# A change to a kernel

A Trainium2 kernel in raw Bass. Each change is traced through the code before it is run; then its result is given, and at the end why.

## The inputs

From the reference program:

~~~python
D_MODEL = 1024
BATCH = 1
SEQ = 256
DEPTH = 2
D_MIX = D_MODEL
HG_WIDTH = D_MIX // 2
HG_HEAD_DIM = 128
HG_HEADS = HG_WIDTH // HG_HEAD_DIM
HG_CHUNK = 64
NSA_WIDTH = D_MIX - HG_WIDTH
NSA_HEAD_DIM = 64
NSA_HEADS = NSA_WIDTH // NSA_HEAD_DIM
NSA_KV_GROUPS = 2
NSA_HPG = NSA_HEADS // NSA_KV_GROUPS
CMP_BLOCK = 32
CMP_STRIDE = 16
CMP_HIDDEN = 128
SLC_BLOCK = 64
SLC_TOPK = 16
SLC_LOCAL = 2
WINDOW = 512
Q_BLOCK = 64
N_BUCKETS = 32
MAX_DISTANCE = 128
D_FF = ((8 * D_MODEL // 3 + 255) // 256) * 256
ALPHA = (2.0 * DEPTH) ** 0.25
BETA = (8.0 * DEPTH) ** -0.25
KV_W = NSA_KV_GROUPS * NSA_HEAD_DIM
SPLIT_SIZES = (HG_WIDTH, HG_WIDTH, HG_WIDTH, HG_WIDTH, NSA_WIDTH, KV_W, KV_W, KV_W, KV_W, KV_W, KV_W, 3 * NSA_HEADS)
D_IN = sum(SPLIT_SIZES)
NEG = -1e30
BIG = 1e9
N_HEADS = 16
HEAD_DIM = 64
A_HEADS = 8
B_HEADS = 8
MOBA_BLOCK = 256
MOBA_TOPK = 3
MOBA_Q_CHUNK = 64
IDX_HEADS = 16
IDX_DIM = 64
DSA_TOPK_MAX = 256
DSA_Q_CHUNK = 128
REL_BUCKETS = 32
D_FF_2 = 2816
def setup_inputs(seed=0):
    out = dict(first_inputs(seed))
    for name, value in second_inputs(seed + 1).items():
        if name != "x":
            out[name + "_2"] = value
    return out
def setup_inputs(seed=0):
    import zlib
    import numpy as np
    out = dict(_drawn_inputs(seed))
    spreads = {}
    factors = {'hg_norm_w': 5.1,
     'cmp_pos_k': 33.812,
     'cmp_pos_v': 7.783,
     'rel_bias': 3.712,
     'idx_k_norm_2': 3.413,
     'ffn_norm_2': 2.725,
     'conv_b_2': 2.748,
     'final_norm_2': 8.002}
    for name, (base, spread) in spreads.items():
        noise = np.random.default_rng([zlib.crc32(name.encode()), seed]).standard_normal(out[name].shape)
        drawn = base * np.exp(spread * noise) if base else spread * noise
        out[name] = jnp.asarray(drawn.astype(out[name].dtype))
    for name, factor in factors.items():
        out[name] = (out[name] * factor).astype(out[name].dtype)
    return out
~~~

## The kernel

This version passes the check below. Parts that the changes do not touch are left out, as marked.

~~~python
from contextlib import ExitStack
import numpy as np
import concourse.bass as bass
from concourse import mybir
ALU = mybir.AluOpType
ACT = mybir.ActivationFunctionType
AX_X = mybir.AxisListType.X
F32 = mybir.dt.float32
F32R = mybir.dt.float32r
U8 = mybir.dt.uint8
P = 128
S = 256
NT = S // P
D = 1024
# ... lines 15 to 18 left out
PIECES = 2 * NT
# ... lines 20 to 29 left out
DH = 64
NC = 15
# ... lines 32 to 37 left out
BUCKETS = 32
BIAS_READS = 6
REV = S + P - 1
CB = 4
CG = (NC + CB - 1) // CB
# ... lines 43 to 48 stand in the diff
def woven(steps):
    out, highs, lows = [], [], []
    for step in steps:
        out.append(step)
        if highs:
            out.append(highs.pop(0))
        if step[0] in ("a", "b", "out") and lows:
            out.append(lows.pop(0))
        name = step[1] if step[0] == "b" else f"out{step[1]}" if step[0] == "out" and step[2:] == (1, 1) else None
        if name is not None:
            out.append(("hi", name, 0))
            highs.append(("hi", name, 1))
            lows += [("lo", name, 0), ("lo", name, 1)]
    return out + highs + lows
def out(r, tt):
# ... lines 64 to 85 stand in the diff
                + [("a", "q0"), ("I", 4), ("b", "q0"), ("I", 5), ("a", "k0"), ("I", 6), ("b", "k0"), ("I", 7)]
                + [("S", 0), ("a", "q1"), ("choose", 0, 4), ("b", "q1"), ("S", 1), ("T", 0)]
                + [("a", "k1"), ("V", 0), ("choose", 0, 4), ("b", "k1"), ("S", 2), ("T", 1)]
                + [("a", "q2"), ("V", 1), ("choose", 1, 4), ("b", "q2"), ("S", 3), ("T", 2)]
                + [("a", "k2"), ("V", 2), ("choose", 1, 4), ("unsel",), ("b", "k2"), ("T", 3)])
    else:
        lead = (halves("q0", "k0")
                + [("S", 0), ("a", "q1"), ("b", "q1"), ("S", 1), ("T", 0)]
                + [("a", "k1"), ("V", 0), ("b", "k1"), ("S", 2), ("T", 1)]
                + [("a", "q2"), ("V", 1), ("b", "q2"), ("S", 3), ("T", 2)]
                + [("a", "k2"), ("V", 2), ("b", "k2"), ("T", 3)])
    return woven([("phase", "tiles")] + lead
                 + [("a", "v2"), ("S", 4), ("V", 3), ("b", "v2"), ("T", 4), ("a", "q3"), ("S", 5), ("V", 4), ("b", "q3")]
                 + [("T", 5), ("a", "k3"), ("V", 5), ("oT", 0), ("b", "k3"), ("a", "v3"), ("S", 6), ("oT", 1), ("b", "v3")]
                 + [("phase", "out")] + out(0, 0) + [("T", 6), ("S", 7)] + out(1, 0) + [("V", 6), ("oT", 2), ("T", 7)]
                 + [("phase", "out1")] + out(0, 1) + [("V", 7)] + out(1, 1) + [("oT", 3)] + out(2, 0))
# ... lines 102 to 108 left out
    for step in plan(l):
# ... lines 110 to 128 left out
def plan_uses(l, closing):
    uses = []
    for step in plan(l):
        kind = step[0]
        if kind == "phase":
            uses.append((None, step[1]))
        elif kind in ("a", "b"):
            if (kind == "b") == closing:
                uses.append(((l, step[1]), "D"))
        elif kind == "hid":
            if step[1:] == ((1, 1) if closing else (0, 0)):
                uses.append(((l, "hid"), "X"))
        elif kind in ("S", "T", "I"):
            uses += [((l, kind, i), kind) for i in pair(step[1])]
        elif kind == "V":
            if step[1] % 2 == 0 and not closing:
                uses.append(((l, "V", step[1] // 2), "V"))
# ... lines 146 to 156 stand in the diff
    "norm": {"N": [0, 1, 2, 3]},
}
def bank_uses(closing=False):
    uses = [(None, "levels"), ((0, "hi0"), "D"), ((0, "hi1"), "D"), (("cmpbias",), "X"), (("biasrow",), "X")]
    for l in range(LAYERS):
        uses += [(None, "levels" if l < 2 else "tiles")] + plan_uses(l, closing) + [(None, "norm")]
        mid, end = norm_after(l)
        uses += behind_norm(mid, [(l, "head", j) for j in range(HEAD)], closing)
        uses += [((l, "up", j), "N") for j in [HEAD] + list(range(HEAD)) + list(range(HEAD + 1, FT))]
        if l < LAYERS - 1:
            uses += behind_norm(4 if end == 3 else end, [(l + 1, name) for name in HEAD_TILES[l + 1]], closing)
    return uses
def bank_slots():
    taken, turn, slots, phase = [0] * 8, {}, {}, None
    for key, kind in bank_uses():
        if key is None:
            phase = kind
            continue
        ring = BANKS[phase][kind]
        at = turn.get(tuple(ring), 0)
        turn[tuple(ring)] = at + 1
        b = ring[at % len(ring)]
# ... lines 179 to 195 stand in the diff
    return first + (second + tiles if closing else tiles + second)
def tail(l, kind):
    last = 3 if kind == "out" else FT // 2 - 1
    return [(l, f"{kind}{j}") for j in range(last - TAIL + 1, last + 1)]
def norm_tail(l, kind):
# ... lines 201 to 203 left out
def turned(key):
    return key is not None and key[1:2] in (("xT",), ("oT",))
def build(nc, a):
    stream = stream_order()
    tile_no = {key: i for i, key in enumerate(stream)}
    full_no = {key: i for i, key in enumerate(k for k, kind in bank_uses(True) if k is not None and kind != "V")}
    slots = bank_slots()
    turned_no = {key: i for i, key in enumerate(k for k, _ in bank_uses() if turned(k))}
    assert len(slots) == len(full_no) + 4 * LAYERS and len(tile_no) == len(stream)
    with ExitStack() as ctx:
        def sb(name, shape, dt=F32):
            return ctx.enter_context(nc.sbuf_tensor(name, shape, dt))
        def sem(name):
            return ctx.enter_context(nc.semaphore(name))
# ... lines 218 to 222 left out
        res = sb("res", [P, NT, D])
# ... lines 224 to 232 left out
        hg_mask = sb("hg_mask", [P, len(HALVES), P], U8)
# ... lines 234 to 252 left out
        gates = sb("gates", [P, NT, 24])
# ... lines 254 to 257 left out
        hid = sb("hid", [P, 30])
# ... lines 259 to 261 left out
        with nc.sbuf_tensor("arena", [P, ARENA], F32) as arena:
# ... lines 263 to 273 left out
            assert used[0] <= ARENA, used
            return arena[:, used[0] - n:used[0]]
        f_t, q_t, k_t, dec0, dec1, lev0, lev1 = [take(D) for _ in range(7)]
        dec, lev = [dec0, dec1], [lev0, lev1]
        b_t = dec1
        mixed = lev0[:, 0:512].rearrange("p (t c) -> p t c", t=NT)
        s_cross = take(512)
        v_hg = take(D).rearrange("p (t c) -> p t c", t=NT)
        g_hg = f_t.rearrange("p (t c) -> p t c", t=NT)
        nq = take(D).rearrange("p (j t) -> p j t", j=4)
        ks2 = take(512).rearrange("p (g t) -> p g t", g=2)
        kw2 = take(512).rearrange("p (g t) -> p g t", g=2)
        v_sw = take(512).rearrange("p (t c) -> p t c", t=NT)
        s_hg = take(D)
        blk = [res[:, i, 512:512 + CMP_KT * 30].rearrange("p (k g n) -> p k g n", k=CMP_KT, g=2) for i in range(2)]
        o_hg = [dec[0][:, 0:512], dec[0][:, 512:1024]]
        o_sq = [dec[1][:, 0:512], dec[1][:, 512:1024]]
        vc8 = res[:, 0, 512:1024].rearrange("p (h d) -> p h d", d=DH)
        cl = res[:, 1, 512:512 + NT * 8 * NC].rearrange("p (t h n) -> p t h n", t=NT, h=8)
        cpT = res[:, 1, 768:768 + 2 * P].rearrange("p (t c) -> p t c", t=NT)
        used[0] = 0
        take(2 * HSLOTS * S)
        h_full = [take(S) for _ in range(2)]
        gate_a = [take(S) for _ in range(2)]
        cval = [take(S) for _ in range(2)]
        cgate = [take(S) for _ in range(2)]
        used[0] += D
        head_rows = [take(2 * S) for _ in range(HEAD)]
# ... lines 302 to 327 left out
        scratch = nc.dram_tensor("bias_rows", (24, REV), F32, kind="Internal").ap()
# ... lines 329 to 341 left out
        bank_full = sem("bank_full")
# ... lines 343 to 362 left out
        diff_done = sem("diff_done")
        decay_done = sem("decay_done")
        level_done = sem("level_done")
        product_done = sem("product_done")
        picked = sem("picked")
# ... lines 368 to 373 stand in the diff
        exp_done = sem("exp_done")
        pv_done = sem("pv_done")
        acc_full = sem("acc_full")
        acc_drained = sem("acc_drained")
        sum_done = sem("sum_done")
# ... lines 379 to 394 left out
        def bank_of(key):
            return bank[:, slots[key][0], :]
        def wait_full(eng, key):
            eng.wait_ge(bank_full, full_no[key] + 1)
        def wait_drained(eng, key):
            eng.wait_ge(bank_drained[slots[key][0]], slots[key][1] + 1)
        def drained(key):
            return bank_drained[slots[key][0]], 1
        def steps(eng, s):
            n = [0]
            def step(ins):
                n[0] += 1
                ins.then_inc(s, 1)
# ... lines 408 to 436 left out
        def split_high(act, i, h):
# ... lines 438 to 444 left out
            act.activation(w_hi[:, i % PARTS, half_tile(h)], raw[:, i % SLOTS, half_tile(h)],
                           ACT.Copy).then_inc(w_hi_done, 1)
# ... lines 447 to 459 left out
        def turned_high(act, key, part):
            wait_full(act, key)
            act.activation(part, bank_of(key).rearrange("p (i t) -> p i t", i=part.shape[1]),
                           ACT.Copy).then_inc(a_hi_done, 1)
        def turned_low(dve, key, part, high):
            dve.wait_ge(a_hi_done, turned_no[key] + X_PARTS + 1)
            dve.tensor_tensor(part, bank_of(key).rearrange("p (i t) -> p i t", i=part.shape[1]), high.bitcast(F32),
                              ALU.subtract).then_inc(*drained(key))
# ... lines 468 to 474 left out
        def bc_mid(ap, n):
            return ap.unsqueeze(1).to_broadcast([ap.shape[0], n, ap.shape[1]])
# ... lines 477 to 484 left out
        def attn_io(l, i):
            half, h = head_of(l, i)
# ... lines 487 to 498 left out
        NLEV = len(HALVES)
        def level_banks(v):
            return bank[:, 4 + 2 * (v % 2):6 + 2 * (v % 2), :].rearrange("p b c -> p (b c)")
# ... lines 502 to 505 left out
        def _(sp):
# ... lines 507 to 525 left out
            for dst, name in ((one_hot_c, "one_hot_c"), (rel_c, "rel_c"), (one_hot[0:BUCKETS, :], "one_hot"),
# ... lines 527 to 529 left out
                sp.dma_start(dst, a[name]).then_inc(start_in, 16)
            load(SLOTS)
            load(SLOTS + 1)
            for dst, name in ((pos[:, :, :, :], "pos"), (head_blocks[:, :], "head_blocks"), (w2[:, :, :], "w2"),
                              (cmp_on[:, :, :], "cmp_on"), (ident[:, :], "ident"), (gnorm[:, :, :], "gnorm"),
                              (idx_norm[:, :], "idx_norm")):
                sp.dma_start(dst, a[name]).then_inc(consts_in, 16)
# ... lines 537 to 542 left out
            for g in range(BIAS_READS):
                heads = slice(g * 24 // BIAS_READS, (g + 1) * 24 // BIAS_READS)
                src = bass.AP(scratch.tensor, heads.start * REV, [[1, P], [REV, 24 // BIAS_READS], [1, S]])
                sp.dma_start(bias_t[:, heads, :], src).then_inc(bias_in, 16)
# ... lines 547 to 554 left out
            for tt in range(NT):
                sp.wait_ge(normed, 8 * PIECES + piece(tt, 1))
                sp.dma_start(a["out"][:, tt, :], res[:, tt, :]).then_inc(out_sem, 16)
# ... lines 558 to 561 left out
        def _(pe):
# ... lines 563 to 567 left out
            def close_bank(ins):
                ins.then_inc(bank_full, 1)
# ... lines 570 to 637 left out
            def level(l, v):
                half = HALVES[v]
                if l * NLEV + v >= 2:
                    pe.wait_ge(picked, l * NLEV + v - 1)
                if v == 0:
# ... lines 643 to 645 left out
                    wait_drained(pe, (l, "hq1"))
                    lhs, rhs = k_t, q_t
                else:
                    pe.wait_ge(level_done, l * (NLEV - 1) + v)
# ... lines 650 to 659 left out
                mm.then_inc(product_done, 1)
            def compress(l, i, part):
                b = open_bank((l, "hid")) if (i, part) == (0, 0) else bank_of((l, "hid"))
                pe.wait_ge(consts_in, CONSTS)
                wait_drained(pe, (l, "kcvc"))
# ... lines 665 to 671 left out
            def compressed(l):
                b = open_bank((l, "kcv"))
                wait_drained(pe, (l, "hid"))
# ... lines 675 to 677 left out
            def compressed_scores(l, odd):
                wait_drained(pe, (l, "kcv"))
                wait_drained(pe, (l, "nq0"))
                wait_drained(pe, (l, "nq1"))
# ... lines 682 to 696 left out
            def compressed_values(l, tt):
                b = open_bank((l, "co", tt))
                wait_drained(pe, (l, "cT"))
                close_bank(pe.matmul(b[:, :], cpT[:, tt, :], vc8[:, :, :].rearrange("p h d -> p (h d)"),
                                     start=True, stop=True))
            def hgrn_values(l, tt):
                b = open_bank((l, "ho", tt))
                pe.wait_ge(picked, (l + 1) * NLEV)
# ... lines 705 to 731 left out
            def values(l, m):
                wait_drained(pe, (l, value_tile(l, 2 * m)))
                group = (l, "V", m // 2)
                b = open_bank(group) if m % 2 == 0 else bank_of(group)
                for i in pair(m):
                    val = attn_io(l, i)[4]
                    wait_drained(pe, (l, "T", i))
                    pt = pT[:, i % 2, :]
                    o0, o1 = [b[:, tt * S + i % 4 * DH:tt * S + (i % 4 + 1) * DH] for tt in range(NT)]
                    pe.matmul(o0, pt[:, 0:P], val(0), start=True, stop=True)
                    pe.matmul(o1, pt[:, P:2 * P], val(0), start=True, stop=False)
                    pe.matmul(o1, pt[:, 2 * P:3 * P], val(1), start=False, stop=True).then_inc(pv_done, 1)
# ... lines 744 to 753 left out
            def turn_outputs(l, r):
                if l < 2 and r < 2:
                    for tt in range(NT):
                        wait_drained(pe, (l, "ho", tt))
                else:
                    wait_drained(pe, (l, "V", (2 * r - 3) if l < 2 else r))
                    if l < 2:
                        for tt in range(NT):
                            wait_drained(pe, (l, "co", tt))
                b = open_bank((l, "oT", r))
                for i in range(2):
                    for tt in range(NT):
                        if l < 2 and r < 2:
                            src = o_hg[tt][:, r * S + i * P:r * S + (i + 1) * P]
                        elif l < 2:
                            src = res[:, tt, (r - 2) * S + i * P:(r - 2) * S + (i + 1) * P]
                        else:
                            src = res[:, tt, r * S + i * P:r * S + (i + 1) * P]
                        mm = pe.transpose(b[:, i * S + tt * P:i * S + (tt + 1) * P], src, ident[:, :])
                close_bank(mm)
            def add_rows(key, left, tt, hf, first, last):
                w = [part.rearrange("p (k c) -> p k c", k=2) for part in weights(key)]
                for kk in range(2):
                    mm = products(bank[:, 4 + 2 * tt + hf, :],
                                  [part[:, kk, tt * P:(tt + 1) * P] for part in left],
                                  [part[:, kk, hf * 512:(hf + 1) * 512] for part in w],
                                  first and kk == 0, last and kk == 1)
                if last:
                    mm.then_inc(acc_full, 1)
                elif (tt, hf) == (NT - 1, 1):
# ... lines 784 to 789 stand in the diff
                for r, tt, hf in rest(l):
                    add_output(l, r, tt, hf)
                x_transposes(norm_after(l)[0], 0)
            def add_tail(l, lefts, norm):
                keys = tail(l, "down")
                for tt in range(NT):
                    for i, (key, left) in enumerate(zip(keys, lefts)):
# ... lines 797 to 800 left out
                        for hf in range(2):
                            add_rows(key, left, tt, hf, False, i == TAIL - 1)
                if norm == 4:
                    x_transposes(norm, 0)
            def turn_heads(l):
                for j in range(HEAD):
                    b = open_bank((l, "up", j))
                    wait_drained(pe, (l, "head", j))
                    for c in range(2):
                        for tt in range(NT):
                            src = tt * S + c * P
# ... lines 812 to 814 left out
            def feed_forward(l):
                for kind, j in ffn_order():
# ... lines 817 to 823 left out
                    elif j < FT // 2 - TAIL:
# ... lines 825 to 827 left out
                        for tt in range(NT):
                            for hf in range(2):
                                add_rows((l, f"down{j}"), hidden(j), tt, hf, j == 0, False)
                end = norm_after(l)[1]
                add_tail(l, [hidden(j) for j in range(FT // 2 - TAIL, FT // 2)], 4 if end == 3 else end)
            def hidden(j):
                i = 2 * j % HSLOTS
# ... lines 835 to 843 stand in the diff
            first_rows()
            half_of_tile((0, "hi0"), True)
            for name in HEAD_TILES[0][1:]:
                half_of_tile((0, name), False)
                half_of_tile((0, name), True)
            pe.wait_ge(start_in, STARTS)
            b = open_bank(("cmpbias",))
            for tt in range(NT):
                for g in range(CG):
                    at = S - 1 + tt * P - 16 * CB * g - 31
                    c = (tt * CG + g) * CB * 8
                    mm = pe.matmul(b[:, c:c + CB * 8], one_hot_c[:, at:at + P], rel_c[:, :],
# ... lines 856 to 860 left out
            for l in range(LAYERS):
                if l > 0:
                    heads = [(l, name) for name in HEAD_TILES[l]]
                    behind_norm_tiles({1: 1, 2: 4, 3: 6}[l], heads, heads)
                for step in plan(l):
# ... lines 866 to 899 left out
                    elif kind == "gtT":
                        wait_drained(pe, (l, "gt"))
# ... lines 902 to 919 left out
        def _(act):
            step = steps(act, act_step)
            def copy_out(key, dst, src=None, scale=1.0):
                wait_full(act, key)
                act.activation(dst, bank_of(key) if src is None else src, ACT.Copy,
                               scale=scale).then_inc(*drained(key))
            def two(ap):
                return ap.rearrange("p (c t) -> p c t", c=2)
            def level_decay(l, v):
                n = l * (NLEV - 1) + v
                half = HALVES[v]
# ... lines 931 to 933 left out
                act.activation(d[:, :, :half], d[:, :, :half], ACT.Exp, scale=-1.0).then_inc(decay_done, 1)
# ... lines 935 to 966 left out
            def up(l, j):
                key = (l, "up", j)
                wait_full(act, key)
                b = bank_of(key)
                if j >= 2:
                    act.wait_ge(h_done, l * FT + j - 1)
                if l < 2:
                    act.activation(gate_a[j % 2], b[:, 0:S], ACT.Silu).then_inc(act_gate, 1)
                else:
                    m = l - 2
                    act.activation(cval[j % 2], b[:, 0:S], ACT.Identity, scale=conv_col[:, m, j, 2:3],
                                   bias=conv_col[:, m, j, 3:4])
                    act.activation(cgate[j % 2], b[:, S:2 * S], ACT.Identity, scale=conv_col[:, m, FT + j, 2:3],
# ... lines 980 to 985 stand in the diff
                if l == 0:
                    act.wait_ge(lb_ready, 1)
                    act.activation(lb_tmp[:, 1, :], lb_tmp[:, 0, :], ACT.Abs)
                step(act.activation(dec[0], f_t, ACT.Abs))
                if l == 0:
# ... lines 991 to 995 left out
            def tile_out(l, name):
                key, i = (l, name), int(name[-1]) if name[-1].isdigit() else 0
                if name[:2] == "hi":
                    copy_out(key, v_hg[:, :, i * S:(i + 1) * S], two(bank_of(key)))
                elif name[:2] == "hf":
                    copy_out(key, f_t[:, i * 512:(i + 1) * 512])
                elif name == "hq0":
                    copy_out(key, q_t[:, 0:512])
                elif name == "hq1":
                    copy_out(key, q_t[:, 512:1024])
                elif name[:2] == "nq":
                    copy_out(key, nq[:, 2 * i:2 * i + 2, :], two(bank_of(key)), scale=-(DH ** -0.5))
                elif name == "kskw":
                    if l == 0:
                        act.wait_ge(rows_out, 16)
                    wait_full(act, key)
                    for kv, dst in enumerate((ks2, kw2)):
                        for g in range(2):
                            for lo in (0, DH):
                                ins = act.activation(dst[lo:lo + DH, g, :],
# ... lines 1016 to 1023 stand in the diff
                if l == 1:
                    act.wait_ge(gap_done, 1)
                    step(act.activation(dec[0], dec[0], ACT.Abs))
                    step(act.activation(dec[0], dec[0], ACT.Exp, scale=-1.0))
                    act.activation(dec[0], dec[0], ACT.Ln, bias=1.0).then_inc(softplus2_done, 1)
                act.wait_ge(kdiff_done, l + 1)
                act.activation(k_t, k_t, ACT.Exp).then_inc(k_done, 1)
            def qkv_out(l, name):
                key, j = (l, name), int(name[-1])
                src = two(bank_of(key))
                if name[:2] == "qi":
                    copy_out(key, qi[:, 2 * j:2 * j + 2, :], src)
                elif name[0] == "q":
                    copy_out(key, q2[:, 2 * j:2 * j + 2, :], src, scale=-(DH ** -0.5))
                elif name[0] == "k":
                    copy_out(key, k2[:, 2 * j:2 * j + 2, :], src)
                else:
                    copy_out(key, v2[:, :, j * S:(j + 1) * S], src)
            def probs(l, m):
                for i in pair(m):
                    half, h = head_of(l, i)
# ... lines 1045 to 1048 left out
                    act.activation(e[:, S:TRI], e[:, S:TRI], ACT.Exp, scale=-1.0,
                                   bias=mxn[:, half, 0, h:h + 1],
                                   accum_out=esum[:, half, 0, h:h + 1]).then_inc(exp_done, 1)
            def hidden_out(l):
# ... lines 1053 to 1055 left out
                for g in range(2):
                    src = bank_of(key)[:, 32 + g * NC:32 + (g + 1) * NC]
                    ins = act.activation(hid_v[:, 4 * g:4 * g + 4, 0:NC], bc_mid(src, 4), ACT.Gelu_apprx_tanh)
                ins.then_inc(*drained(key))
            def hgrn_squares(l, tt):
# ... lines 1061 to 1064 left out
                for h in range(HG_HEADS):
                    ins = act.activation(o_sq[tt][:, h * P:(h + 1) * P], bank_of(key)[:, h * P:(h + 1) * P],
# ... lines 1067 to 1071 left out
            def index_keys(l):
                key = (l, "kwT")
                wait_full(act, key)
                for tt in range(NT):
                    ins = act.activation(small[:, tt, 0:80], bank_of(key)[:, tt * 80:(tt + 1) * 80], ACT.Copy)
                ins.then_inc(*drained(key))
# ... lines 1078 to 1083 left out
            def index_relu(l, m):
                for i in pair(m):
# ... lines 1086 to 1089 left out
                    act.activation(relu[i % 2], bank_of(key)[:, 0:TRI], ACT.Relu,
                                   scale=DH ** -0.5).then_inc(*drained(key))
            for i in range(X_PARTS):
                act.wait_ge(x_in[i], 16)
                act.activation(a_hi[:, 2 * i:2 * i + 2, :], xT0[:, 2 * i:2 * i + 2, :], ACT.Copy).then_inc(a_hi_done, 1)
# ... lines 1095 to 1101 left out
            for l in range(LAYERS):
# ... lines 1103 to 1105 left out
                for step_ in plan(l):
                    kind = step_[0]
                    if kind == "b":
                        (tile_out if l < 2 else qkv_out)(l, step_[1])
                    elif kind == "hi":
                        split_half_behind(act, (l, step_[1]), split_high, step_[2])
                    elif kind == "gates":
# ... lines 1113 to 1121 stand in the diff
                        probs(l, step_[1])
                    elif kind == "I":
                        index_relu(l, step_[1])
                    elif kind == "oT":
                        turned_high(act, (l, "oT", step_[1]), mixed_part(l, step_[1])[0])
                    elif kind == "hid" and step_[1:] == (1, 1):
                        hidden_out(l)
                    elif kind == "gt":
                        key = (l, "gt")
                        wait_full(act, key)
                        act.activation(gate_rows, bank_of(key)[0:24, 0:S], ACT.Exp, scale=-1.0).then_inc(*drained(key))
                    elif kind == "cs" and step_[1] == 1:
                        act.wait_ge(cmp_logit, l + 1)
                        act.activation(cl[:, :, :, :], cl[:, :, :, :], ACT.Exp, scale=-1.0).then_inc(cmp_exp, 1)
                    elif kind == "ho":
# ... lines 1137 to 1148 left out
        def _(dve):
            step = steps(dve, dve_step)
            def level_product(l, v):
                n = l * (NLEV - 1) + v
                half = HALVES[v]
                dve.wait_ge(decay_done, n)
                if n > 2:
                    dve.wait_ge(product_done, l * NLEV + v - 1 if v > 2 else l * NLEV)
                d, o = blocks(dec[v % 2], half), blocks(lev[v % 2], half)
                dve.tensor_tensor(o[:, :, :half], d[:, :, :half], blocks(k_t, half)[:, :, :half], ALU.mult)
                dve.tensor_tensor(o[:, :, half:], d[:, :, half:], blocks(q_t, half)[:, :, half:],
                                  ALU.mult).then_inc(level_done, 1)
            def pick(l, v):
                dve.wait_ge(product_done, l * NLEV + v + 1)
# ... lines 1163 to 1173 stand in the diff
                    key = (l, "S", i)
                    wait_full(dve, key)
                    if i >= LBUFS:
                        wait_full(dve, (l, "T", i - LBUFS))
                    b, o = bank_of(key), lbuf[:, i % LBUFS, :]
# ... lines 1179 to 1192 left out
                    dve.nop().then_inc(*drained(key))
            def probs_turned(l, m):
                for i in pair(m):
# ... lines 1196 to 1199 left out
                    dve.tensor_copy(pT[:, i % 2, :], bank_of(key)[:, 0:TRI]).then_inc(*drained(key))
            def mix(l, g):
                dve.wait_ge(exp_done, l * HEADS + 4 * g + 4)
                half, h = head_of(l, 4 * g)
# ... lines 1204 to 1209 left out
                if l < 2 and g == 2:
                    for tt in range(NT):
                        wait_drained(dve, (l, "co", tt))
# ... lines 1213 to 1215 left out
                if l < 2 and g > 0:
                    step(dve.tensor_tensor(mixed.rearrange("p t (h d) -> p t h d", h=4), ps, w, ALU.mult))
                    dve.tensor_tensor(res[:, :, c], res[:, :, c], mixed, ALU.add).then_inc(*drained(key))
                elif l < 2:
                    dve.tensor_tensor(res[:, :, c].rearrange("p t (h d) -> p t h d", h=4), ps, w,
                                      ALU.mult).then_inc(*drained(key))
                else:
                    dve.tensor_tensor(res[:, :, g * S:(g + 1) * S].rearrange("p t (h d) -> p t h d", h=4), ps, w,
                                      ALU.mult).then_inc(*drained(key))
# ... lines 1225 to 1229 left out
            def norm(n, tt):
                st = nstat[:, tt, :]
                for hf in range(2):
                    c = half_rows(hf)
                    at = sum_of(n) * PIECES + piece(tt, hf)
                    rows = (res if n < 4 else x)[:, tt, c]
                    if n == 4:
                        dve.wait_ge(normed, normed_by(3, tt, hf))
                    else:
                        dve.wait_ge(acc_full, at)
# ... lines 1240 to 1242 left out
                        if 0 < n < 4:
                            dve.wait_ge(normed, normed_by(n - 1, tt, hf))
# ... lines 1245 to 1247 left out
                        else:
                            dve.tensor_tensor(rows, x[:, tt, c], acc, ALU.add).then_inc(acc_drained, 1)
                        dve.wait_ge(acc_drained, at)
                    ins = dve.bn_stats(st[:, 6 * hf:6 * hf + 6], rows)
# ... lines 1252 to 1300 left out
            def up(l, j):
# ... lines 1302 to 1304 left out
                if l < 2:
                    dve.wait_ge(act_gate, l * FT + j + 1)
                    dve.tensor_tensor(full, gate_a[j % 2], b[:, S:2 * S], ALU.mult).then_inc(*drained(key))
                    wait_drained(dve, key)
                else:
                    m = l - 2
                    dve.wait_ge(conv_in, m * FT + j + 1)
                    for tap in (1, 0):
                        lag = 2 - tap
                        for i, c in enumerate((cval[j % 2], cgate[j % 2])):
                            ins = dve.scalar_tensor_tensor(
# ... lines 1316 to 1319 left out
                    ins.then_inc(conv_done, 1)
                    dve.wait_ge(conv_done, m * FT + j + 1)
                    dve.nop().then_inc(*drained(key))
# ... lines 1323 to 1343 left out
            def start():
# ... lines 1345 to 1350 left out
                for tt in range(NT):
                    src = bank_of(key)[:, tt * CG * CB * 8:tt * CG * CB * 8 + NC * 8].rearrange("p (n h) -> p h n", h=8)
                    ins = dve.tensor_tensor(cmp_bias[:, tt, :, :], src, bc_mid(cmp_off[:, tt, :], 8), ALU.add)
                ins.then_inc(*drained(key))
# ... lines 1355 to 1358 left out
                dve.nop().then_inc(*drained(key))
            def hgrn_logs(l):
# ... lines 1361 to 1366 left out
                dve.tensor_tensor(k_t, b_t, f_t, ALU.subtract).then_inc(kdiff_done, 1)
            def hgrn_sums(l):
# ... lines 1369 to 1374 left out
                for h in range(HG_HEADS):
                    ins = dve.tensor_tensor_scan(f_t[:, h * S:(h + 1) * S], ones[:, 0:1].to_broadcast([P, S]),
                                                 b_t[:, h * S:(h + 1) * S], 0.0, ALU.mult, ALU.add)
                ins.then_inc(cumsum_done, 1)
            def hgrn_start(l, v):
                if v == 1:
                    dve.wait_ge(k_done, l + 1)
                    wait_drained(dve, (l, "hq0"))
                    wait_drained(dve, (l, "hq1"))
# ... lines 1384 to 1390 left out
            def blocks_out(l):
                key = (l, "kcvc")
                wait_full(dve, key)
                for i in range(2):
                    for g in range(2):
                        for par in range(2):
                            at = i * S + par
                            full = bank_of(key)
                            base = full[g * DH:(g + 1) * DH, at:at + 1]
                            src = bass.AP(base.tensor, base.offset,
                                          [list(base.ap[0]), [2, CMP_KT], [16, NC]])
                            lo = par * DH
                            ins = dve.tensor_tensor(blk[i][lo:lo + DH, :, g, :], src,
                                                    bc_last(pos[lo:lo + DH, l, i, :], NC), ALU.add)
                ins.then_inc(*drained(key))
            def compressed_out(l):
# ... lines 1407 to 1409 left out
                dve.tensor_tensor(vc8[:, :, :], bc_mid(bank_of(key)[:, DH:2 * DH], 8),
                                  bc_last(head_blocks[:, :], DH), ALU.mult).then_inc(*drained(key))
            def gates_out(l):
# ... lines 1413 to 1415 left out
                dve.tensor_scalar(gf, bank_of(key)[:, 0:48], 1.0, None, ALU.add).then_inc(*drained(key))
                wait_drained(dve, key)
                step(dve.reciprocal(gf, gf))
            def compressed_logits(l, odd):
                key = (l, "cs", odd)
                wait_full(dve, key)
                src = bank_of(key)[:, 0:P].rearrange("p (t j n) -> p t j n", t=NT, j=4)[:, :, :, 0:NC]
                for tt in range(NT):
                    ins = dve.tensor_tensor(cl[:, tt, odd::2, :], src[:, tt, :, :],
                                            cmp_bias[:, tt, odd::2, :], ALU.add)
                ins.then_inc(*drained(key))
            def compressed_probs(l):
                wait_drained(dve, (l, "cs", 0))
                wait_drained(dve, (l, "cs", 1))
# ... lines 1430 to 1435 left out
                for tt in range(NT):
                    ins = dve.tensor_tensor(cmx[:, 2, 8 * tt:8 * tt + 8], cmx[:, 1, 8 * tt:8 * tt + 8],
# ... lines 1438 to 1440 left out
                for tt in range(NT):
                    ins = dve.tensor_tensor(cp[:, tt, :, 0:NC], cl[:, tt, :, :], bc_mid(cmp_on[:, tt, :], 8),
                                            ALU.mult)
                ins.then_inc(cmp_prob, 1)
            def hgrn_out(l):
# ... lines 1446 to 1448 left out
                for tt in range(NT):
                    key = (l, "ho", tt)
                    for h in range(HG_HEADS):
                        c = slice(h * P, (h + 1) * P)
                        ins = dve.scalar_tensor_tensor(o_hg[tt][:, c], bank_of(key)[:, c],
                                                       stat[:, 8 + 4 * tt + h:9 + 4 * tt + h], g_hg[:, tt, c],
                                                       ALU.mult, ALU.mult)
                    ins.then_inc(*drained(key))
# ... lines 1457 to 1478 left out
            for l in range(LAYERS):
# ... lines 1480 to 1483 left out
                for step_ in plan(l):
                    kind = step_[0]
                    if kind == "b" and l < 2:
                        tile_out(l, step_[1])
                    elif kind == "lo":
                        split_half_behind(dve, (l, step_[1]), split_low, step_[2])
                    elif kind == "logs":
                        hgrn_logs(l)
                    elif kind == "sums":
                        hgrn_sums(l)
# ... lines 1494 to 1500 stand in the diff
                        logits(l, step_[1])
                    elif kind == "T":
                        probs_turned(l, step_[1])
                    elif kind == "V" and step_[1] % 2 == 1:
                        mix(l, step_[1] // 2)
                    elif kind == "I":
                        index_sums(l, step_[1])
                    elif kind == "choose":
                        if step_[1:] == (0, 4):
                            dve.wait_ge(relu_used, 16)
                        choose(step_[1], step_[2])
                    elif kind == "unsel":
                        dve.tensor_scalar(unsel, score, 1.5 * NEG, -NEG, ALU.is_gt, ALU.mult).then_inc(unsel_done, 1)
                    elif kind == "oT":
                        high, low = mixed_part(l, step_[1])
# ... lines 1516 to 1524 left out
                    elif kind == "cT":
                        key = (l, "cT")
                        wait_full(dve, key)
                        dve.tensor_copy(cpT[:, :, :].rearrange("p t c -> p (t c)"),
                                        bank_of(key)[:, 0:2 * P]).then_inc(*drained(key))
                    elif kind == "co":
                        key = (l, "co", step_[1])
                        wait_full(dve, key)
                        rows = res[:, step_[1], :]
                        wait_drained(dve, (l, "V", 1))
                        dve.tensor_tensor(rows[:, 0:S], rows[:, 0:S], bank_of(key)[:, 0:S], ALU.add)
                        dve.tensor_copy(rows[:, S:2 * S], bank_of(key)[:, S:2 * S]).then_inc(*drained(key))
# ... lines 1537 to 1548 left out
        def _(pool):
            step = steps(pool, pool_step)
            pool.memset(s_hg, 0.0).then_inc(zeroed, 1)
# ... lines 1552 to 1563 left out
            for l in range(2):
                pool.wait_ge(cumsum_done, l + 1)
                for v in range(1, NLEV):
                    n = l * (NLEV - 1) + v
                    half = HALVES[v]
                    if v > 2:
                        pool.wait_ge(level_done, n - 2)
                    src = blocks(f_t, half)
                    mid = src[:, :, half - 1:half].to_broadcast([P, D // (2 * half), 2 * half])
                    pool.tensor_tensor(blocks(dec[v % 2], half), src, mid, ALU.subtract).then_inc(diff_done, 1)
                wait_full(pool, (l, "hid"))
# ... lines 1575 to 1582 stand in the diff
                ins.then_inc(g_scaled, 1)
                next_gains(2 * l + 1, a["ln2_g"][l], a["ln2_b"][l])
                if l == 1:
                    pool.dma_start(gain4, a["rms_g"][0].partition_broadcast(P)).then_inc(gain4_in, 16)
                    pool.dma_start(w_idx_in, a["w_idx"]).then_inc(w_idx_loaded, 16)
# ... lines 1588 to 1601 left out
            for h in range(16):
                ins = pool.tensor_tensor(bias_t[:, 8 + h, :], bias_t[:, 8 + h, :],
                                         neglog, ALU.add)
            ins.then_inc(bias_log, 1)
# ... lines 1606 to 1625 left out
    for v, half in enumerate(HALVES):
# ... lines 1627 to 1650 left out
def layout(i):
    cols = {}
    for l in range(2):
        w = i["w_in"][l]
        at = dict(zip(("hq", "hf", "hi", "hg", "nq", "kc", "vc", "ks", "vs", "kw", "vw", "gt"),
# ... lines 1656 to 1724 left out
~~~

## The check

Each version is built for the chip and then run in the instruction-level simulator with its race detector on. The run must end, and the outputs must be finite and agree with the reference within bounds. A version can fail by a data race, a semaphore race, a deadlock, NaN or inf, wrong values, a read of memory that it has not written, or a refusal by the build. The simulator fills memory that was never written with NaN and refuses most reads of bytes that still belong to an earlier tile.

## Change 1, to the kernel above

~~~diff
--- before.py
+++ after.py
@@ -43,6 +43,7 @@
 LBUFS = 4
 HALVES = [0, 128, 64, 32, 16, 8, 4, 2, 1]
 TRI = S + P
+BY_BLOCKS = (128, 64, 32)
 HEAD_TILES = {0: ["hi0", "hi1"], 1: ["hi0", "hi1"], 2: ["v0", "v1"], 3: ["v0", "v1"]}
 def halves(*names):
     return [(half, name) for name in names for half in ("a", "b")]
@@ -64,22 +65,25 @@
     return [("out", r, tt, hf) for hf in range(2)]
 def plan(l):
     if l < 2:
-        levels = ([("level", 0), ("b", "nq0"), ("level", 1), ("a", "kcvc"), ("level", 2), ("b", "kcvc"), ("level", 3)]
-                  if l == 0 else
-                  [("b", "nq0"), ("level", 0), ("a", "kcvc"), ("level", 1), ("b", "kcvc"), ("level", 2), ("level", 3)])
-        return woven(halves("hf0", "hf1") + [("a", "hq0"), ("gates",), ("b", "hq0"), ("logs",), ("a", "hq1"), ("sums",), ("b", "hq1")]
-                     + [("a", "kskw"), ("decay", 1), ("b", "kskw"), ("decay", 2), ("a", "nq0")] + levels
-                     + [("a", "vsvw"), ("hid", 0, 0), ("level", 4), ("b", "vsvw"), ("hid", 0, 1), ("level", 5)]
-                     + [("a", "hg0"), ("hid", 1, 0), ("level", 6), ("b", "hg0"), ("hid", 1, 1), ("level", 7)]
-                     + [("a", "hg1"), ("kcv",), ("level", 8), ("b", "hg1"), ("gt",), ("phase", "heads")]
-                     + [("S", 0), ("gtT",), ("ho", 0), ("ho", 1), ("a", "nq1"), ("S", 1), ("T", 0)]
-                     + [("b", "nq1"), ("V", 0), ("S", 2), ("T", 1), ("ho_out",), ("oT", 0), ("oT", 1), ("V", 1), ("S", 3)]
-                     + [("phase", "out")] + out(0, 0) + [("T", 2), ("cs", 0), ("cs", 1)]
-                     + out(1, 0) + [("V", 2), ("S", 4), ("T", 3), ("cT",), ("S", 5), ("V", 3), ("phase", "out1")]
-                     + out(0, 1) + [("T", 4), ("co", 0), ("co", 1), ("S", 6), ("V", 4)]
-                     + out(1, 1) + [("T", 5), ("oT", 2), ("S", 7), ("V", 5)]
-                     + out(2, 0) + [("T", 6), ("T", 7), ("V", 6), ("V", 7)]
-                     + [("out", 2, 1, 0), ("oT", 3), ("out", 2, 1, 1)])
+        lead = halves("hf0", "hf1") + [("a", "hq0"), ("gates",), ("b", "hq0"), ("logs",), ("a", "hq1")]
+        if l == 0:
+            levels = ([("sums",), ("b", "hq1"), ("a", "kskw"), ("decay", 1), ("b", "kskw"), ("decay", 2)]
+                      + [("a", "nq0"), ("level", 0), ("b", "nq0"), ("level", 1), ("a", "kcvc"), ("level", 2), ("b", "kcvc")]
+                      + [("level", 3), ("a", "hg0"), ("level", 4), ("b", "hg0"), ("level", 5), ("gt",), ("a", "hg1")])
+        else:
+            levels = ([("b", "hq1"), ("sums",), ("a", "kskw"), ("b", "kskw"), ("decay", 1), ("a", "nq0"), ("decay", 2)]
+                      + [("b", "nq0"), ("level", 0), ("a", "kcvc"), ("level", 1), ("b", "kcvc"), ("level", 2)]
+                      + [("a", "hg0"), ("level", 3), ("b", "hg0"), ("level", 4), ("gt",), ("a", "hg1"), ("level", 5)])
+        levels += ([("level", 6), ("hid", 0, 0), ("hid", 0, 1), ("b", "hg1"), ("level", 7), ("a", "vsvw"), ("silu",)]
+                   + [("level", 8), ("hid", 1, 0), ("hid", 1, 1), ("phase", "heads"), ("ho", 0), ("ho", 1)])
+        return woven(lead + levels + [("b", "vsvw"), ("kcv",), ("gtT",), ("S", 0), ("a", "nq1"), ("S", 1), ("ho_out",)]
+                     + [("b", "nq1"), ("T", 0), ("phase", "out"), ("S", 2), ("oT", 0), ("oT", 1), ("out", 0, 0, 0)]
+                     + [("V", 0), ("T", 1), ("out", 0, 0, 1), ("S", 3), ("V", 1), ("out", 1, 0, 0), ("T", 2), ("S", 4)]
+                     + [("phase", "out1"), ("out", 1, 0, 1), ("V", 2), ("cs", 0), ("cs", 1), ("T", 3), ("out", 0, 1, 0)]
+                     + [("S", 5), ("V", 3), ("out", 0, 1, 1), ("T", 4), ("cT",), ("S", 6), ("out", 1, 1, 0), ("V", 4)]
+                     + [("T", 5), ("co", 0), ("co", 1), ("out", 1, 1, 1), ("oT", 2), ("S", 7), ("V", 5), ("T", 6)]
+                     + [("out", 2, 0, 0), ("V", 6), ("T", 7), ("out", 2, 0, 1), ("V", 7), ("out", 2, 1, 0), ("oT", 3)]
+                     + [("out", 2, 1, 1)])
     if l == 2:
         lead = ([("kw",)] + halves("qi0") + [("kwT",)] + halves("qi1") + [("kiT",)]
                 + [("a", "qi2"), ("I", 0), ("b", "qi2"), ("I", 1), ("a", "qi3"), ("I", 2), ("b", "qi3"), ("I", 3)]
@@ -146,11 +150,11 @@
         elif kind in ("kcv", "gt", "gtT", "cT", "kw", "kwT", "kiT"):
             uses.append(((l, kind), "X"))
         elif kind in ("cs", "co", "ho", "oT"):
-            uses.append(((l, kind, step[1]), "O" if kind == "oT" else "X"))
+            uses.append(((l, kind, step[1]), {"oT": "O", "ho": "H"}.get(kind, "X")))
     return uses
 BANKS = {
-    "levels": {"D": [0, 1], "X": [2, 3]},
-    "heads": {"D": [0], "S": [1, 5], "T": [2, 6], "V": [3], "X": [7, 4], "O": [7, 6]},
+    "levels": {"D": [1, 0], "X": [2, 3]},
+    "heads": {"D": [0], "S": [1, 5], "T": [2, 6], "V": [3], "X": [6, 2], "H": [7, 4], "O": [7, 4]},
     "tiles": {"D": [0, 4], "I": [2, 6, 3, 7], "S": [1, 5], "T": [2, 6], "V": [3], "X": [7], "O": [7, 6]},
     "out": {"S": [0, 1, 2, 6, 7], "T": [0, 1, 2, 6, 7], "V": [3], "X": [0, 1, 2, 6, 7], "O": [0, 1, 2, 6, 7]},
     "out1": {"S": [0, 1, 2], "T": [0, 1, 2], "V": [3], "X": [0, 1, 2], "O": [0, 1, 2]},
@@ -179,17 +183,11 @@
         slots[key] = (b, taken[b])
         taken[b] += 1
     return slots
-def upper_keys(l, name):
-    slots, found = bank_slots(), {}
-    for key, kind in plan_uses(l, False):
-        if key is None:
-            if kind == name:
-                break
-            continue
-        b, n = slots[key]
-        if b in {"out": (4, 5), "out1": (6, 7)}[name]:
-            found[b] = key
-    return list(found.values())
+def before_output(l, b):
+    slots = bank_slots()
+    uses = plan_uses(l, False)
+    uses = uses[:uses.index((None, "out" if b < 6 else "out1"))]
+    return [key for key, _ in uses if key is not None and slots[key][0] == b][-1]
 def behind_norm(n, heads, closing):
     first, second = [[((n, "xT", tt, q), "N") for q in range(2)] for tt in range(NT)]
     tiles = [(key, "N") for key in heads]
@@ -368,6 +366,7 @@
         cmp_logit = sem("cmp_logit")
         cmp_exp = sem("cmp_exp")
         cmp_prob = sem("cmp_prob")
+        silu_hg = sem("silu_hg")
         g_scaled = sem("g_scaled")
         hg_rstd = sem("hg_rstd")
         logit_done = sem("logit_done")
@@ -784,6 +783,8 @@
                     mm.then_inc(rows_used, 1)
             def add_output(l, r, tt, hf):
                 wait_drained(pe, (l, "oT", r))
+                if r == 0:
+                    wait_drained(pe, before_output(l, 4 + 2 * tt + hf))
                 add_rows((l, f"out{r}"), mixed_part(l, r), tt, hf,
                          r == 0, r == 3)
             def rest_of_output(l):
@@ -835,9 +836,8 @@
                 return h_hi[:, i:i + 2, :], h_lo[:, i:i + 2, :]
             def phase(l, name):
                 if name in ("out", "out1"):
-                    for key in upper_keys(l, name):
-                        wait_drained(pe, key)
-                elif l < 2:
+                    return
+                if l < 2:
                     pe.wait_ge(picked, (l + 1) * NLEV)
                 if l > 0:
                     pe.wait_ge(acc_drained, 2 * l * PIECES)
@@ -980,6 +980,19 @@
                                    bias=conv_col[:, m, FT + j, 3:4]).then_inc(conv_in, 1)
                     act.wait_ge(conv_done, m * FT + j + 1)
                     act.activation(gate_a[j % 2], cgate[j % 2], ACT.Silu).then_inc(silu_done, 1)
+            def pick_blocks(l, v):
+                half = HALVES[v]
+                act.wait_ge(product_done, l * NLEV + v + 1)
+                act.wait_ge(picked, l * NLEV + v)
+                src = level_banks(v)
+                if half == P:
+                    ins = act.activation(s_cross, src[:, 0:512], ACT.Copy)
+                else:
+                    src, dst = [ap.rearrange("p (n t) -> p n t", t=P) for ap in (src, s_hg)]
+                    for at in range(0, P, 2 * half):
+                        rows, cols = slice(at, at + half), slice(at + half, at + 2 * half)
+                        ins = act.activation(dst[rows, :, cols], src[rows, :, cols], ACT.Copy)
+                ins.then_inc(picked, 1)
             def hgrn_gates(l):
                 wait_drained(act, (l, "hf0"))
                 wait_drained(act, (l, "hf1"))
@@ -1016,8 +1029,7 @@
                                                      bank_of(key)[g * DH:(g + 1) * DH, kv * S:(kv + 1) * S], ACT.Copy)
                     ins.then_inc(*drained(key))
                 elif name[:2] == "hg":
-                    wait_full(act, key)
-                    act.activation(g_hg[:, :, i * S:(i + 1) * S], two(bank_of(key)), ACT.Silu).then_inc(*drained(key))
+                    copy_out(key, g_hg[:, :, i * S:(i + 1) * S], two(bank_of(key)))
                 elif name == "vsvw":
                     copy_out(key, v_sw[:, :, :], two(bank_of(key)))
             def hgrn_keys(l):
@@ -1113,9 +1125,15 @@
                         hgrn_gates(l)
                     elif kind == "sums":
                         hgrn_keys(l)
+                    elif kind == "silu":
+                        for i in range(2):
+                            wait_drained(act, (l, f"hg{i}"))
+                        act.activation(g_hg[:, :, :], g_hg[:, :, :], ACT.Silu).then_inc(silu_hg, 1)
                     elif kind == "decay":
                         level_decay(l, step_[1])
                     elif kind == "level":
+                        if HALVES[step_[1]] in BY_BLOCKS:
+                            pick_blocks(l, step_[1])
                         if 1 <= step_[1] <= NLEV - 3:
                             level_decay(l, step_[1] + 2)
                     elif kind == "S":
@@ -1163,11 +1181,8 @@
                 if v > 0:
                     dve.wait_ge(picked, l * NLEV + v)
                 src = level_banks(v)
-                if HALVES[v] == P:
-                    dve.tensor_copy(s_cross, src[:, 0:512]).then_inc(picked, 1)
-                else:
-                    dve.copy_predicated(s_hg.rearrange("p (n t) -> p n t", t=P), bc_mid(hg_mask[:, v, :], 8),
-                                        src.rearrange("p (n t) -> p n t", t=P)).then_inc(picked, 1)
+                dve.copy_predicated(s_hg.rearrange("p (n t) -> p n t", t=P), bc_mid(hg_mask[:, v, :], 8),
+                                    src.rearrange("p (n t) -> p n t", t=P)).then_inc(picked, 1)
             def logits(l, m):
                 for i in pair(m):
                     half, h, _, _, _, bh, indexed = attn_io(l, i)
@@ -1494,7 +1509,8 @@
                     elif kind == "decay":
                         hgrn_start(l, step_[1])
                     elif kind == "level":
-                        pick(l, step_[1])
+                        if HALVES[step_[1]] not in BY_BLOCKS:
+                            pick(l, step_[1])
                         if 1 <= step_[1] <= NLEV - 3:
                             level_product(l, step_[1] + 2)
                     elif kind == "S":
@@ -1575,8 +1591,7 @@
                 if l > 0:
                     pool.wait_ge(normed, 2 * l * PIECES)
                 load_gains(a["ln1_g"][l], a["ln1_b"][l])
-                for i in range(2):
-                    wait_drained(pool, (l, f"hg{i}"))
+                pool.wait_ge(silu_hg, l + 1)
                 for tt in range(NT):
                     g3 = g_hg[:, tt, :].rearrange("p (h v) -> p h v", h=HG_HEADS)
                     ins = pool.tensor_tensor(g3, g3, bc_mid(gnorm[:, l, :], HG_HEADS), ALU.mult)
~~~

### Trace

1. Hunks in order.
 - `BY_BLOCKS = (128, 64, 32)` names the halves of levels 1, 2 and 3.
 - `plan(l)` for l < 2 is reordered: hg0/hg1 move ahead of vsvw, the hid steps move late, a `("silu",)` step appears, and single `out` steps are interleaved with attention.
 - `plan_uses` gives `ho` its own kind "H". `BANKS` changes D in levels to [1, 0], heads X to [6, 2], and heads H and O to [7, 4].
 - `upper_keys` becomes `before_output(l, b)`.
 - A semaphore `silu_hg` is added.
 - `add_output` waits on `before_output` when r == 0, and `phase` returns early for out/out1.
 - `pick_blocks` on ACT writes s_cross and s_hg from the level banks and increments `picked`.
 - The hg tile is drained by a plain copy into `g_hg`, with Silu done later in place.
 - The ACT and DVE loops split the picks, and DVE `pick` loses its s_cross branch.
 - Pool waits `silu_hg` in place of the drained waits on hg0 and hg1.

2. `pick_blocks` geometry. For half 64, `range(0, 128, 128)` gives at = 0, rows 0:64, columns 64:128. For half 32, at = 0 and 64 give rows 0:32 and 64:96, columns 32:64 and 96:128. `level_product` puts k in `[:half]` and q in `[half:]`, so a key-first-half by query-second-half block is the wanted one. ACT may read PSUM as fp32 and write SBUF, and the start partitions 0 and 64 are regular.

3. Can two engines incrementing `picked` race? ACT at level v waits `picked >= l*NLEV + v` before its increment. DVE waits the same when v > 0. For l = 0, DVE raises 0→1 (v=0), ACT 1→2, 2→3 and 3→4, then DVE waits 4 at v = 4. For l = 1, v = 0 follows DVE's own v = 8. The increments form a chain. The writes of s_hg follow that chain too, so ACT's v = 2 write comes after DVE's v = 0 write.

4. Level banks: `level_banks(v)` is 4,5 for even v and 6,7 for odd v. PE at level v waits `picked >= l*NLEV + v - 1`, so level v-2 has been picked before its bank pair is rewritten. ACT reading 6,7 at v = 3 while PE writes 4,5 at v = 4 touches different banks. The s_cross rewrite in layer 1 follows `product_done >= 11`, from a PE matmul issued after layer 0's ho matmuls; matmuls complete in program order per the Trainium skill's page "TensorE: Matmul & The Clock Gate".

5. Could the new ACT wait lock? At step level 1, ACT waits product_done 2. PE's level 1 needs level_done 1 from DVE's earlier `hgrn_start`. ACT then does level_decay(3), whose diff needs `level_done` 1 through `pool.wait_ge(level_done, n - 2)`. DVE's product(3) needs `decay_done` 3 and product_done 2. At v = 4, DVE picks and ACT only decays. No cycle shows in the printed lines.

6. Moved hg tiles. `g_hg = f_t.rearrange("p (t c) -> p t c", t=NT)`: the destination of hg0 is the storage of f_t. `copy_out(key, g_hg[:, :, i * S:(i + 1) * S], ...)` with i = 0 writes f_t columns 0:256 and 512:768. The question is who still reads f_t then. Pool does, for every v from 1 to 8: `src = blocks(f_t, half)`, followed by `pool.tensor_tensor(blocks(dec[v % 2], half), src, mid, ALU.subtract).then_inc(diff_done, 1)`. The cumulative sum must stay in f_t until diff 8 is finished.

7. Old order on ACT: `("a", "hg0"), ("hid", 1, 0), ("level", 6), ("b", "hg0")`. ACT's level 6 runs `level_decay(l, 8)`, which takes diff 8's output in place before hg0 is drained, so the overwrite followed the last f_t read. In the new layer 0 the order is `("a", "hg0"), ("level", 4), ("b", "hg0"), ("level", 5)`. At level 4 ACT runs `level_decay(l, 6)`, so only diff 6 is known finished. Its copy into f_t comes next on ACT, ahead of `level_decay` 7 and 8.

8. Does anything else order diffs 7 and 8 before that copy? `copy_out` has one wait, `wait_full(act, key)`, on PE closing hg0. PE closes it after its own level 4, which waits `level_done` 4. Diff 7 is held by `level_done` 5 and diff 8 by `level_done` 6. PE's level 5 comes only after "b hg0", so the closing does not imply even level_done 5. With DVE, product(6) needs decay 6 from ACT, issued just before the copy; level_done 6 comes only after that, and diff 8 after that. Nothing puts diff 8 ahead of the copy.

9. Is there the opposite order, copy before diff? Diff 8's chain back to ACT is level_done 6 ← decay_done 6, an activation before the copy. The copy's own increment is the drained semaphore of its bank, which Pool does not wait on in this level loop. So the pair is unordered both ways: ACT write against Pool read of SBUF columns 0:256 and 512:768. The wait lines of `level_decay` (931 to 933) are left out; even if they waited on diff n exactly, that is only 6 here, and they cannot wait on diff 8, since diff 8 depends on decay 6.

10. Layer 1 is earlier still: `("a", "hg0"), ("level", 3), ("b", "hg0"), ("level", 4)`, where only decay 5 has been passed, so diffs 6, 7 and 8 are exposed. hg1 in layer 0 is drained after level 6 and is ordered; in layer 1 it also follows level 6.

11. Remaining places. The deferred Silu waits drained for hg0 and hg1 and signals `silu_hg`; Pool waits l + 1, which replaces the removed drained waits. `before_output` finds a key for each bank: ho 1 on 4, S 1 on 5, kcv first on 6, ho 0 on 7; in layers 2 and 3, D covers 4, S 5, T 6 and X or O 7. The list is never empty. The removed upper_keys waits are replaced for each accumulator bank at r == 0.

12. Weighing: the ACT and bank rewiring closes through `picked` and the drained waits. The moved hg0 drain overwrites f_t while Pool's diffs 7 and 8 of layer 0 are still due, on every schedule unordered. Wrong decays would follow, but the race detector should report the unordered write and read first. The forecast is a data race in layer 0 on the f_t/g_hg storage.

Verdict before the run: it fails with a data race (chance of passing: 4 in 100).

### Result

The version failed with a data race.

~~~text
RaceCondition: Single-core race (core 0)
WRITE(arena) without proper synchronization with prior op READ(arena) which is Pool instruction #18, but this WRITE is only synchronized with Pool instructions through #17.
Prior Instruction I-16607 :  PL TensorTensor wait:S[level_done]>=5 out=[dt.float32@arena_set+4096:[[12288, 128], [1, 1024]]] in=[dt.float32@arena_set:[[12288, 128], [1, 1024]], dt.float32@arena_set+1:[[12288, 128], [4, 256], [0, 4]]] op=AluOpType.subtract  update:S[diff_done]++1
Current Instruction I-11482 : ACT Activation wait:S[bank_full]>=12 out=[dt.float32@arena_set:[[12288, 128], [512, 2], [1, 256]]] in=[dt.float32@bank_set:[[4096, 128], [1, 512]], 0, 1, 0] func=ActivationFunctionType.Copy  update:S[bank_drained0]++1
~~~

## Trying a fix

Steps 6 to 10 found it: the Pool read waiting `level_done`>=5 is layer 0's diff 7, and the ACT write is hg0's copy into `f_t`. ACT must await the layer's last `diff_done`; layer 1's copy must follow `level_decay(6)`, or that wait deadlocks.

~~~diff
--- before.py
+++ after.py
@@ -74,5 +74,5 @@
             levels = ([("b", "hq1"), ("sums",), ("a", "kskw"), ("b", "kskw"), ("decay", 1), ("a", "nq0"), ("decay", 2)]
                       + [("b", "nq0"), ("level", 0), ("a", "kcvc"), ("level", 1), ("b", "kcvc"), ("level", 2)]
-                      + [("a", "hg0"), ("level", 3), ("b", "hg0"), ("level", 4), ("gt",), ("a", "hg1"), ("level", 5)])
+                      + [("a", "hg0"), ("level", 3), ("level", 4), ("b", "hg0"), ("gt",), ("a", "hg1"), ("level", 5)])
         levels += ([("level", 6), ("hid", 0, 0), ("hid", 0, 1), ("b", "hg1"), ("level", 7), ("a", "vsvw"), ("silu",)]
                    + [("level", 8), ("hid", 1, 0), ("hid", 1, 1), ("phase", "heads"), ("ho", 0), ("ho", 1)])
@@ -1030,4 +1030,5 @@
                     ins.then_inc(*drained(key))
                 elif name[:2] == "hg":
+                    act.wait_ge(diff_done, (l + 1) * (NLEV - 1))
                     copy_out(key, g_hg[:, :, i * S:(i + 1) * S], two(bank_of(key)))
                 elif name == "vsvw":
~~~

`diff_done` reaches 8 or 16 only after Pool's last read of `f_t` in the layer. Diff 8 needs `level_done` 6 or 14, whose decay, PE level 4 and DVE product all precede the copy in both plans, so the new wait should not lock. The moved step keeps the order of bank keys. The remaining risk is a second race in the rearranged attention, `silu` or `before_output` parts, or in left-out lines. Chance of passing: 80 in 100.

The patched version passed the check.

The run confirms that the added wait and the moved layer 1 step clear the race in one build and lock nothing; the patched version was not run on a chip. It cures the fault, since the copy follows diff 8 in both layers. The overlap that it removes, ACT's copy of hg0 beside Pool's last diffs, was itself the race, since both touch `f_t`. The same wait before hg1 repeats an order that `level_decay(l, 8)` likely already gave. Neither hunk was tested alone.

## Why change 1 failed

The deciding rule is in the code and the message: a write into an aliased buffer must be ordered after the last reader on another engine, not only after an earlier iteration of it. Before the change ACT ran `("level", 6)`, hence `level_decay(l, 8)`, before draining hg0. The Trainium skill's architecture page calls unsynced concurrent access to the same memory a real hazard. A chip could read gate values into the decays of levels 7 and 8.

The trace in hindsight. The forecast was right. Steps 6 to 8 decided it: the alias, ACT at decay 6, and diffs 7 and 8 not covered.

Step 11 is right about ho 1 on bank 4, but for 6 and 7 it names keys that are not the ones returned: `before_output` returns `[-1]`, the last use, and for banks 6 and 7 it searches up to "out1". With two heads per step, layer 0 gives key S 3 on 5, T 4 on 6 and T 5 on 7. In layers 2 and 3 the last uses of 6 and 7 come from the "out" ring. That the list is never empty holds.

Step 9 touched left-out lines 931 to 933; the message settles that doubt for layer 0. Step 10's layer 1 exposure never showed in a run of its own. It matters for the patched version: a wait for the last diff before that copy would have locked with the copy still ahead of level 4, so level 4 had to move first.

To carry over. When a schedule change moves a write into an aliased buffer earlier, list every remaining reader on other engines and check which iteration the writer's waits cover, not merely that some wait on that engine exists.
